# A change to a kernel

A Trainium2 kernel in raw Bass. Each change is traced through the code before it is run; then its result is given, and at the end why.

## The inputs

From the reference program:

~~~python
D_MODEL = 1024
BATCH = 1
SEQ = 256
DEPTH = 2
GRID_W = 64
HEAD_DIM = 128
ATTN_WIDTH = D_MODEL
N_HEADS = ATTN_WIDTH // HEAD_DIM
N_KV_HEADS = 2
GROUP = N_HEADS // N_KV_HEADS
KV_WIDTH = N_KV_HEADS * HEAD_DIM
Q_BLOCK = 128
ROPE_THETA = 10000.0
ROPE_HALF = HEAD_DIM // 2
POOL_WINDOWS = (2, 4, 8, 16)
N_POOL_GROUPS = 4
POOL_WIDTH = D_MODEL // 2
POOL_GROUP_DIM = POOL_WIDTH // N_POOL_GROUPS
IN_COLS = ATTN_WIDTH + 2 * KV_WIDTH + POOL_WIDTH + 2 * D_MODEL
N_PEER_HEADS = 8
PEER_QUERY_DIM = 512
SUBKEY_DIM = PEER_QUERY_DIM // 2
N_KEYS = 128
N_EXPERTS = N_KEYS * N_KEYS
PEER_TOPK = 16
TOKEN_BLOCK = 128
N_ADA = 6
EPS = 1e-6
DEPTH_2 = 4
N_MIXERS = 3
HEAD_DIM_2 = 64
ROT_DIM = HEAD_DIM_2 // 4
ROPE_THETA_2 = 500000.0
NORM_EPS = 1e-6
D_FF = 4 * D_MODEL
DIFF_HEADS = D_MODEL // (2 * HEAD_DIM_2)
DIFF_QK_WIDTH = DIFF_HEADS * 2 * HEAD_DIM_2
DIFF_V_DIM = 2 * HEAD_DIM_2
DIFF_IN = 2 * DIFF_QK_WIDTH + DIFF_HEADS * DIFF_V_DIM
DENSE_Q_BLOCK = 128
MOBA_TOPK = 3
def setup_inputs(seed=0):
    out = dict(first_inputs(seed))
    for name, value in second_inputs(seed + 1).items():
        if name != "x":
            out[name + "_2"] = value
    return out
def setup_inputs(seed=0):
    import zlib
    import numpy as np
    out = dict(_drawn_inputs(seed))
    spreads = {}
    factors = {'q_norm_w': 8.0,
     'k_norm_w': 8.0,
     'pool_scale': 2.972,
     'mlp_norm_g_2': 3.204,
     'diff_lam_q2_2': 4.059,
     'diff_subln_g_2': 3.852,
     'swa_b_in_2': 25.668,
     'swa_sinks_2': 18.377,
     'final_norm_g_2': 7.86}
    for name, (base, spread) in spreads.items():
        noise = np.random.default_rng([zlib.crc32(name.encode()), seed]).standard_normal(out[name].shape)
        drawn = base * np.exp(spread * noise) if base else spread * noise
        out[name] = __import__('jax').numpy.asarray(drawn.astype(out[name].dtype))
    for name, factor in factors.items():
        out[name] = (out[name] * factor).astype(out[name].dtype)
    return out
~~~

## The kernel

This version passes the check below. Parts that the changes do not touch are left out, as marked.

~~~python
from contextlib import ExitStack
import concourse.bass as bass
import numpy as np
from concourse import mybir
F32 = mybir.dt.float32
F32R = mybir.dt.float32r
I32 = mybir.dt.int32
U32 = mybir.dt.uint32
ALU = mybir.AluOpType
ACT = mybir.ActivationFunctionType
AX = mybir.AxisListType.X
P = 128
D = 1024
S = 256
NT = S // P
KC = D // P
UC = 512
RING = 4
RING2 = 2
NPC = 4
# ... lines 21 to 23 left out
HD1 = 128
# ... lines 25 to 27 left out
NKEY = 128
NEXP = NKEY * NKEY
TOPK = 16
GB = 8
# ... lines 32 to 45 left out
COFF = {}
CW = 0
# ... lines 48 to 50 left out
CRES = COFF["m8"][0]
def const_table():
    t = np.zeros((P, CW), np.float32)
    def put(name, a):
        lo, hi = COFF[name]
# ... lines 56 to 69 left out
    for w in POOL_WINDOWS:
        lo = np.clip(tok - w // 2, 0, S)
# ... lines 72 to 108 left out
class Counts:
    def __init__(self, ring=RING):
        self.ring = ring
        self.unit = 0
# ... lines 113 to 119 left out
        self.out = 0
        self.slot = [0] * ring
    def next_slot(self):
        s = self.unit % self.ring
# ... lines 124 to 132 stand in the diff
        "expert_u", "expert_v", "final_norm_w"]
INS2 = ["positions_2", "attn_norm_g_2", "mlp_norm_g_2", "diff_w_in_2", "diff_w_out_2",
        "diff_lam_q1_2", "diff_lam_k1_2", "diff_lam_q2_2", "diff_lam_k2_2", "diff_subln_g_2",
        "moba_w_in_2", "moba_w_out_2", "swa_w_in_2", "swa_b_in_2", "swa_sinks_2", "swa_w_out_2",
        "mlp_w_up_2", "mlp_w_down_2", "final_norm_g_2"]
def program(nc, T, out):
    with ExitStack() as ctx:
        def sb(name, shape, dt=F32):
            return ctx.enter_context(nc.sbuf_tensor(name, shape, dt))
        def sem(name):
            return ctx.enter_context(nc.semaphore(name))
        ctx.enter_context(nc.allow_non_contiguous_dma(reason="small parameter vectors"))
        const = sb("const", [P, CRES])
        def cst(name):
            lo, hi = COFF[name]
            return const[:, lo:hi]
# ... lines 149 to 155 left out
        proj = sb("proj", [P, NT, 4096])
        ring_at = nc.sbuf_base
        ring = sb("ring", [P, RING, KC, UC])
        vbuf_at = nc.sbuf_base
        vbuf = sb("vbuf", [P, GB, D])
        rowb = sb("rowb", [P, 2, D])
        prow = sb("prow", [P, P])
        pcol = sb("pcol", [P, P])
        modc = sb("modc", [P, 48])
        cact = sb("cact", [P, KC])
        aff = sb("aff", [P, 4, KC])
        wrow = sb("wrow", [P, 4, P])
# ... lines 168 to 193 left out
        lin = ctx.enter_context(nc.psum_tensor("lin", [P, 4, 512], F32))
        psT = ctx.enter_context(nc.psum_tensor("psT", [P, 2, 512], F32))
        psS = ctx.enter_context(nc.psum_tensor("psS", [P, 2, 512], F32))
# ... lines 197 to 211 left out
        ring3 = ring[:, 3, :, :].rearrange("p k n -> p (k n)")
        ring2 = ring[:, 2, 2:8, :].rearrange("p k n -> p (k n)")
        pr1 = pr[:, :, :, :].rearrange("p a b s -> p (a b s)")
        def vrow(i):
            if i < 8:
                return vbuf[:, i, :]
            if i < 12:
                return ring3[:, (i - 8) * D:(i - 7) * D]
            return ring2[:, (i - 12) * D:(i - 11) * D] if i < 15 else pr1
        def idx_at(cb):
            return psS[:, 0, 32 * (cb % 2):32 * (cb % 2) + TOPK]
        def w_at(cb):
# ... lines 224 to 229 stand in the diff
        def split_tensor(name, shape, at):
            return nc.alloc_sbuf_tensor_at(name, shape, F32R, offset=at)
        ws = split_tensor("weights_split", [P, NPC, 2, D], ring_at + 2 * 4 * KC * UC)
        xh = split_tensor("xT_high", [P, KC, S], xT_at)
        xl = split_tensor("xT_low", [P, KC, S], vbuf_at + 2 * 4 * D)
        a_s = split_tensor("act_split", [P, 2, 2, 4 * S], proj_at)
        def rl(b):
            return proj[:, 1, b * 1024:(b + 1) * 1024]
        def raw_piece(slot, p, kind, w):
            if kind == "block":
                return ring[:, slot, :, p * P:(p + 1) * P]
            return ring[:, slot, :, :].rearrange("p k n -> p (k n)")[:, p * w:(p + 1) * w]
        def part(p, which, kind, w):
# ... lines 243 to 248 stand in the diff
        x_ready = sem("x_ready")
        n_sq = sem("norm_squares")
        n_rec = sem("norm_reciprocal")
        n_rstd = sem("norm_rstd")
        xn_ready = sem("xn_ready")
        tr_done = sem("transposed")
        tr_used = sem("transposes_copied")
        lin_done = sem("linear_done")
        lin_used = sem("linear_copied")
        p_tr = sem("params_transposed")
        p_col = sem("params_in_columns")
        s_cact = sem("c_activated")
        s_ada = sem("ada_done")
        acc_ready = sem("ada_partial_sums_ready")
# ... lines 263 to 278 left out
        sk_ld = [sem(f"sub_keys_loaded{i}") for i in range(2)]
# ... lines 280 to 313 left out
        achain = sem("act_step")
        pchain = sem("pool_step")
        s_out = sem("output_stored")
# ... lines 317 to 324 stand in the diff
                   idx_ready, u_free, v_free, h_ready, gate_ready, gelu_ready,
                   s_m8, ri_ready, it_done, it_used, rw_ready, wt_done, wst_ready,
                   rl_done, a_done, dchain, achain]]
# ... lines 328 to 331 left out
        def layer_end(eng, l):
            eng.sem_inc(arrive, 1)
            wait_loop(eng, go, l + 1)
# ... lines 335 to 353 stand in the diff
                sp.dma_start(prow[0:48, :], T["ada_b"][l].rearrange("(r j) -> r j", j=P)).then_inc(s_par, 16)
                sp.dma_start(prow[48:56, :], T["norm_mix_w"][l].rearrange("(r j) -> r j", j=P)).then_inc(s_par, 16)
# ... lines 356 to 370 stand in the diff
                for n in range(2):
                    unit(C, cols_of(T["w_attn_o"][l], n * UC, UC), (lin_done, n + 9))
                for n in range(2):
                    unit(C, cols_of(T["w_out"][l], n * UC, UC), (lin_done, n + 13))
                def head_loads(h, j, first):
                    if first:
                        sp.wait_ge(lin_done, 9 + j)
                    else:
                        wait_loop(sp, q_done, h - 1)
                    sp.dma_start(ring[:, j, :, :], cols_of(T["w_query"][l], h * UC, UC)
                                 if isinstance(h, int) else
                                 T["w_query"][l].rearrange("(k p) (h n) -> h p k n", p=P, n=UC)[h]).then_inc(ld[j], 16)
                    if first:
                        sp.wait_ge(lin_done, 13)
# ... lines 385 to 394 stand in the diff
                sp.wait_ge(x_ready, 2)
                wait_loop(sp, arrive, 4 * l + 4, alone=True)
                for group in cleared:
                    for s in group:
                        sp.sem_clear(s)
                sp.sem_inc(go, 1)
            C = Counts(RING2)
            sp.dma_start(rowb[:, 0, :], T["final_norm_w"].rearrange("(a d) -> a d", a=1).to_broadcast([P, D])).then_inc(s_par, 16)
            sp.dma_start(rowb[:, 1, :], T["final_norm_g_2"].rearrange("(a d) -> a d", a=1).to_broadcast([P, D])).then_inc(s_par, 16)
            sp.dma_start(prow[0:32, :], T["attn_norm_g_2"].rearrange("l (r j) -> (l r) j", j=P)).then_inc(s_par, 16)
            sp.dma_start(prow[32:64, :], T["mlp_norm_g_2"].rearrange("l (r j) -> (l r) j", j=P)).then_inc(s_par, 16)
            sp.dma_start(posi[:, :], T["positions_2"].rearrange("a (t p) -> p (a t)", p=P)).then_inc(s_par, 16)
            sp.dma_start(wrow[:, 0:2, :], T["diff_subln_g_2"].rearrange("(a l) d -> a l d", a=1).to_broadcast([P, 2, P])).then_inc(s_par, 16)
            sp.dma_start(sinks[:, :], T["swa_sinks_2"].to_broadcast([P, 16])).then_inc(s_par, 16)
            sp.dma_start(bias_row[:, 0:SWA_IN], T["swa_b_in_2"].to_broadcast([P, SWA_IN])).then_inc(s_par, 16)
            for i, m in enumerate(MIXERS2):
                slot = i // 3
                if m is DIFF:
                    if slot:
                        sp.wait_ge(lam_x, 1)
                    for v, name in enumerate(("q1", "k1", "q2", "k2")):
                        sp.dma_start(lamv[:, v, :], T[f"diff_lam_{name}_2"][slot:slot + 1, :].to_broadcast([P, HD2])).then_inc(lam_e, 16)
# ... lines 417 to 419 left out
                def unit2(src, kc=KC, cols=UC):
                    slot, _ = C.next_slot()
                    if C.unit > RING2:
                        sp.wait_ge(lo_ready, NPC * (C.unit - RING2))
                    dst = ring[:, slot, :, :].rearrange("p k n -> p (k n)")[:, 0:kc * cols]
                    sp.dma_start(dst.rearrange("p (k n) -> p k n", k=kc), src).then_inc(ld[slot], 16)
# ... lines 426 to 434 left out
                with sp.Fori(0, 3) as r:
                    for k, src in enumerate((down[2 * r], up[2 * r + 2], down[2 * r + 1], up[2 * r + 3])):
# ... lines 437 to 439 left out
                        sp.dma_start(dst.rearrange("p (k n) -> p k n", k=KC if k % 2 else 4), src).then_inc(ld[at], 16)
# ... lines 441 to 444 left out
            sp.wait_ge(xn_ready, 2)
# ... lines 446 to 448 left out
        def _(pe):
            def tr_group(C, srcs):
                if C.tr >= 2:
                    pe.wait_ge(tr_used, C.tr - 1)
                for n, src in enumerate(srcs):
                    mm = pe.transpose(psT[:, C.tr % 2, n * P:(n + 1) * P], src, ident)
                mm.then_inc(tr_done, 1)
# ... lines 456 to 459 left out
            def norm(C):
                C.norm += 1
                C.xn += 2
                pe.wait_ge(xn_ready, C.xn)
                tr_all(C, xn)
            def linear(C, lhs, kc, rhs, cols):
                pair = 2 * (C.lin % 2)
                if C.lin >= 2:
                    pe.wait_ge(lin_used, C.lin - 1)
                for t in range(NT):
                    for k in range(kc):
                        mm = pe.matmul(lin[:, pair + t, 0:cols], lhs[:, k, t * P:(t + 1) * P], rhs[:, k, :],
                                       start=(k == 0), stop=(k == kc - 1))
                C.lin += 1
                return mm.then_inc(lin_done, 1)
            def linear_units(C, lhs, n, cols=UC):
                for _ in range(n):
                    slot, landed = C.next_slot()
                    pe.wait_ge(ld[slot], landed)
                    w = ring[:, slot, :, :].rearrange("p k n -> p (k n)")[:, 0:KC * cols].rearrange("p (k n) -> p k n", k=KC)
                    linear(C, lhs, KC, w, cols)
            def attention(C, m):
                pe.wait_ge(lin_used, C.lin)
                tr0 = C.tr
                if C.tr:
                    pe.wait_ge(tr_used, C.tr)
# ... lines 486 to 494 left out
                pe.wait_ge(tr_used, C.tr)
                for i in range(m.nsub + 4):
                    if i < m.nsub:
                        g = C.sc + i
                        qb, kb, lo, hi = m.score_operands(i)
                        if g >= 2:
                            pe.wait_ge(sc_used, g - 1)
                        for t in range(NT):
                            n = m.keys(t)
                            mm = pe.matmul(psS[:, g % 2, t * S:t * S + n], qkT[lo:hi, qb, t * P:(t + 1) * P],
                                           qkT[lo:hi, kb, 0:n], start=True, stop=True)
                        mm.then_inc(sc_done, 1)
                    o = m.head_at(i, 2)
                    if o is not None:
# ... lines 509 to 512 left out
                        for n, (kt, t) in enumerate(m.blocks()):
                            mm = pe.transpose(psT[:, g % 2, n * P:(n + 1) * P],
                                              pr[:, g % 2, t, kt * P:(kt + 1) * P], ident)
                        mm.then_inc(pt_done, 1)
# ... lines 517 to 521 left out
            def values(C, m, o):
# ... lines 523 to 528 left out
                for t in range(NT):
                    mine = [(n, kt) for n, (kt, tt) in enumerate(m.blocks()) if tt == t]
                    for n, kt in mine:
                        mm = pe.matmul(lin[:, g % 2, t * m.width:(t + 1) * m.width],
# ... lines 533 to 540 stand in the diff
                    mm = pe.matmul(row[n], ones, acc, start=True, stop=True)
                else:
                    for j in range(4):
                        mm = pe.matmul(psS[:, 0, 4 * n + j:4 * n + j + 1], acc[:, j * P:(j + 1) * P], ones[:, 0:1],
# ... lines 545 to 558 stand in the diff
                for n in range(8):
                    slot, landed = UNIT_AT["in", n]
                    pe.wait_ge(ld[slot], landed)
                    linear(C, xT, KC, ring[:, slot, :, :], UC)
                    for a in {0: [4], 1: [5], 2: [6], 6: [7], 7: [8, 9]}.get(n, []):
                        ada_sum(a)
# ... lines 565 to 568 left out
                for g in range(NPG):
                    for kt in range(NT):
                        lo = COFF["pool"][0] + (g * NT + kt) * S
                        mm = pe.matmul(psS[:, g // 2, (g % 2) * S:(g % 2 + 1) * S],
                                       proj[:, kt, 1536 + g * P:1536 + (g + 1) * P], const[:, lo:lo + S],
                                       start=(kt == 0), stop=(kt == NT - 1))
# ... lines 575 to 580 stand in the diff
                mm.then_inc(pl_mm, 1)
                ada_sum(11)
                pe.wait_ge(tok_ready, 1)
                tr_all(C, tokb)
                pe.wait_ge(tr_used, C.tr)
                for n in range(2):
# ... lines 587 to 596 stand in the diff
                for n in range(2):
# ... lines 598 to 603 stand in the diff
                def query(h, j, first):
                    wait_loop(pe, sk_ld[j], 16 if isinstance(h, int) and h < 2 else (h - j) * 8 + 16)
                    if not (isinstance(h, int) and h == 0):
                        wait_loop(pe, ps_used, h)
                        wait_loop(pe, q_used, h)
                        wait_loop(pe, sk_used, h)
                    for q in range(2):
                        for c in range(2):
                            mm = pe.transpose(psT[:, 0, (2 * q + c) * NKEY:(2 * q + c + 1) * NKEY],
                                              skn[:, j, q, c * P:(c + 1) * P], ident)
                    mm.then_inc(sk_done, 1)
                    wait_loop(pe, ld[j], (h - j) * 8 + 16 * (qbase + 1))
                    for b in (2, 3, 0, 1):
                        if b == 0:
                            wait_loop(pe, sk_used, h + 1)
                        for k in range(KC):
                            mm = pe.matmul(psT[:, b // 2, (b % 2) * S:(b % 2 + 1) * S], ring[:, j, k, b * P:(b + 1) * P],
                                           xT[:, k, :], start=(k == 0), stop=(k == KC - 1))
                    mm.then_inc(q_done, 1)
                    wait_loop(pe, q_used, h + 1)
                    for t in range(NT):
                        for q in range(2):
                            for c in range(2):
                                mm = pe.matmul(psS[:, 1, (2 * t + q) * NKEY:(2 * t + q + 1) * NKEY],
                                               qTx[:, 2 * q + c, t * P:(t + 1) * P], skT[:, 2 * q + c, :],
                                               start=(c == 0), stop=(c == 1))
                    mm.then_inc(ps_done, 1)
                def indices_by_pair(c, cb):
# ... lines 632 to 634 left out
                    pe.matmul(idx_at(cb), rep_i[:, cb % 2, :], cst("g16"), start=True, stop=True,
                              skip_group_check=True).then_inc(it_done, 1)
                def weights_by_pair(h, j, t, ahead=True):
# ... lines 638 to 642 left out
                    pe.matmul(w_at(cb), rep_w, cst("g16"), start=True, stop=True, skip_group_check=True).then_inc(wt_done, 1)
                def expert_sum(h, j, t, ahead=True):
# ... lines 645 to 647 left out
                    for s in range(NSET):
# ... lines 649 to 651 left out
                        for half in range(2):
                            for b in range(4):
                                mm = pe.matmul(lin[32 * b:32 * b + 32, 2 * half + t, :], wst[:, cb % 2, 4 * b + s, :],
                                               vrow(SETROWS * s + b)[:, half * 512:(half + 1) * 512], start=False, stop=False,
                                               skip_group_check=True)
                        mm.then_inc(v_free, 1)
# ... lines 658 to 661 left out
                pe.wait_ge(tr_used, C.tr)
                pe.wait_ge(lin_used, C.lin)
                for b in range(4):
                    mm = pe.matmul(lin[:, b, :], ident, cst("zero"), start=True, stop=False, skip_group_check=True)
# ... lines 666 to 680 left out
                for b in range(4):
                    mm = pe.matmul(lin[:, b, :], ident, cst("zero"), start=False, stop=True, skip_group_check=True)
# ... lines 683 to 693 left out
            def linear2(cols):
# ... lines 695 to 697 left out
                for p in range(NPC):
                    pe.wait_ge(lo_ready, NPC * C.unit + p + 1)
                    for t in range(NT):
                        for kk in range(2):
# ... lines 702 to 704 left out
                            mm = three(lin[:, pair + t, 0:cols], (xh[:, k, tok], xl[:, k, tok]), w,
# ... lines 706 to 716 left out
            for i, m in enumerate(MIXERS2):
# ... lines 718 to 737 left out
                def up(n, b, q0):
                    if not (isinstance(n, int) and n + ub < 2):
                        wait_loop(pe, rl_done, n + (ub - 1))
                    for p in range(NPC):
                        wait_loop(pe, lo_ready, q0 + (p + 1))
                        for k in range(KC):
                            w = [ws[:, p, q, k * P:(k + 1) * P] for q in range(2)]
                            mm = three((psT, psS)[b][:, p // 2, (p % 2) * S:(p % 2 + 1) * S], w,
                                       (xh[:, k, :], xl[:, k, :]), k == 0, k == KC - 1)
                        mm.then_inc(pc_used, 1)
                def down(n, b, q0):
                    wait_loop(pe, a_done, n + (ub + 1))
                    for p in range(NPC):
                        wait_loop(pe, lo_ready, q0 + (p + 1))
                        for t in range(NT):
                            a = [a_s[:, b, q, p * S + t * P:p * S + (t + 1) * P] for q in range(2)]
                            for half in range(2):
                                w = [ws[:, p, q, half * 512:(half + 1) * 512] for q in range(2)]
                                mm = three(lin[:, 2 * half + t, :], a, w, False, False)
                        mm.then_inc(pc_used, 1)
                def last_down(n, b, q0):
                    pe.wait_ge(a_done, n + (ub + 1))
                    for half in range(2):
                        for p in range(NPC):
                            pe.wait_ge(lo_ready, q0 + (p + 1))
                            for t in range(NT):
                                a = [a_s[:, b, q, p * S + t * P:p * S + (t + 1) * P] for q in range(2)]
                                w = [ws[:, p, q, half * 512:(half + 1) * 512] for q in range(2)]
                                mm = three(lin[:, 2 * half + t, :], a, w, False, p == NPC - 1)
                            if half == 1:
                                mm.then_inc(pc_used, 1)
                        if half == 0:
                            mm.then_inc(lin_done, 1)
# ... lines 771 to 783 left out
        def _(act):
            chain = [0]
            def link(ins):
                chain[0] += 1
                ins.then_inc(achain, 1)
                act.wait_ge(achain, chain[0])
            def norm(C):
                if C.x:
                    act.wait_ge(x_ready, C.x)
                n = C.norm
                for t in range(NT):
                    if t:
                        act.wait_ge(n_sq, 2 * n + 1)
                    elif n:
                        act.wait_ge(n_rstd, n)
                    act.activation(tokb[:, 0, :], x[:, t, :], ACT.Square, accum_out=st[:, t:t + 1]).then_inc(n_sq, 1)
                act.wait_ge(n_rec, n + 1)
                act.activation(st[:, 4:6], st[:, 2:4], ACT.Sqrt).then_inc(n_rstd, 1)
                C.norm += 1
                C.xn += 2
            def attention(C, m):
                for i in range(m.nsub + 2):
# ... lines 806 to 813 left out
                    if i < m.nsub:
# ... lines 815 to 832 left out
                        if m is SWA:
                            a = act.activation(st[:, 20 + 2 * (g % 2):22 + 2 * (g % 2)], st[:, 12 + 2 * (g % 2):14 + 2 * (g % 2)],
                                               ACT.Exp, bias=sinks[:, i:i + 1])
# ... lines 836 to 847 stand in the diff
                    pair = 2 * (C.lin % 2)
                    a = act.activation(proj[:, :, n * UC:(n + 1) * UC], lin[:, pair:pair + 2, :],
                                       ACT.Copy if n < 4 else ACT.Sigmoid)
                    a.then_inc(lin_used, 1)
# ... lines 852 to 855 left out
                attention(C, GQA)
                act.wait_ge(pl_mm, 1)
                act.wait_ge(pv_done, C.out)
# ... lines 859 to 864 stand in the diff
                C.x += 1
                act.wait_ge(tr_used, 4 + 5 + 4)
                norm(C)
# ... lines 868 to 900 left out
            def row_squares(C):
                act.wait_ge(x_ready, C.x)
                n = C.norm
                for t in range(NT):
                    if t:
                        act.wait_ge(n_sq, 2 * n + 1)
                    act.activation(tokb[:, 0, :], x[:, t, :], ACT.Square, accum_out=st[:, t:t + 1]).then_inc(n_sq, 1)
                C.norm += 1
            def row_rstd(C, i):
                act.wait_ge(n_rec, C.norm)
                act.activation(st[:, 4:6], st[:, 2:4], ACT.Sqrt).then_inc(n_rstd, 1)
                act.wait_ge(n_rstd, i + 2)
            def high_at(slot, landed, q0, kind, w, first=False):
                wait_loop(act, ld[slot], landed)
                for p in range(NPC):
                    if not first:
                        wait_loop(act, pc_used, q0 + (p + 1 - NPC))
                    act.activation(part(p, 0, kind, w), raw_piece(slot, p, kind, w), ACT.Copy).then_inc(hi_ready, 1)
# ... lines 919 to 922 left out
            def xT_high(C, gains):
                for k in range(0, KC, 2):
                    act.wait_ge(tr_done, C.tr + 1)
# ... lines 926 to 1001 left out
        def _(dve):
            chain = [0]
            def link(ins):
                chain[0] += 1
                ins.then_inc(dchain, 1)
                dve.wait_ge(dchain, chain[0])
# ... lines 1008 to 1010 left out
            def restart_chain():
                dve.sem_clear(dchain)
                chain[0] = 0
# ... lines 1014 to 1149 left out
            def probs(C, m, s):
# ... lines 1151 to 1159 left out
                for t in range(NT):
# ... lines 1161 to 1168 left out
                    else:
                        ins = dve.scalar_tensor_tensor(out=pr[:, o % 2, t, 0:n], in0=rope_t[:, 2 * (g % 2) + t, 0:n], scalar=rt,
                                                       in1=pr[:, o % 2, t, 0:n], op0=ALU.mult, op1=ALU.add)
# ... lines 1172 to 1175 left out
            def head_rms(src, heads, lo, ready):
                for t in range(NT):
                    for name, (a, n) in enumerate(heads):
                        sq = xn[:, t, 0:n * P]
                        link(dve.tensor_tensor(sq, src[:, t, a:a + n * P], src[:, t, a:a + n * P], ALU.mult))
                        link(dve.tensor_reduce(st[:, lo:lo + n], sq.rearrange("p (h d) -> p h d", d=P), AX, ALU.add))
                        lo += n
                r = st[:, 24:lo]
                link(dve.tensor_scalar(r, r, 1.0 / P, EPS, ALU.mult, ALU.add))
# ... lines 1185 to 1216 stand in the diff
                dve.wait_ge(p_tr, 1)
# ... lines 1218 to 1231 stand in the diff
                head_rms(proj, ((0, NQ1), (D, NKV1)), 24, 1)
                for t in range(NT):
                    for h in range(NQ1 + NKV1):
                        sl = proj[:, t, h * P:(h + 1) * P]
                        gain = wrow[:, 0 if h < NQ1 else 1, :]
# ... lines 1237 to 1240 left out
                    v = proj[:, t, 0:nh * P].rearrange("p (h r e f) -> p h r e f", r=2, e=2, f=32)
                    tmp = xn[:, :, :].rearrange("p t d -> p (t d)")
                    for r in range(2):
# ... lines 1244 to 1253 left out
                        link(dve.tensor_tensor(x2, tt[2], tt[3], ALU.add))
                for n in range(7, 10):
                    ada_unit(n)
# ... lines 1257 to 1259 left out
                dve.wait_ge(lin_used, C.lin)
# ... lines 1261 to 1263 left out
                for n in (10, 11):
                    ada_unit(n)
                for half in range(2):
# ... lines 1267 to 1272 stand in the diff
                    gc = (2048 if n < 2 else 3072) + (n % 2) * UC
                    for t in range(NT):
                        to = xn[:, t, cols] if n < 2 else tokb[:, t, cols]
                        link(dve.tensor_tensor(to, lin[:, pair + t, :], proj[:, t, gc:gc + UC], ALU.mult))
                    dve.sem_inc(lin_used, 1)
                    C.lin += 1
# ... lines 1279 to 1287 stand in the diff
                    link(dve.max_index(iu[:, 0:8], v[:, 0:8], src))
                    link(dve.match_replace(work, v[:, 0:8], src, -3e38))
                    link(dve.max(v[:, 8:16], work))
                    link(dve.max_index(iu[:, 8:16], v[:, 8:16], work))
                def topk(h, j, t):
                    cb = NT * j + t
                    restart_chain()
                    if t == 0:
                        wait_loop(dve, ps_done, h + 1)
                        link(dve.tensor_copy(topb[:, :, 0, :], psS[:, 1, :].rearrange("p (a n) -> p a n", n=NKEY)))
# ... lines 1298 to 1317 left out
                        link(dve.tensor_tensor(m(2 + q), down(posfl[:, q, :]), along(cst("iota")), ALU.is_equal))
# ... lines 1319 to 1335 left out
                def dots(h, j, t, ahead=True):
                    cb = NT * j + t
                    c = (h - j) * 2 + cb
                    for k in range(TOPK):
                        n = 16 * cb + k
                        wait_loop(dve, u_ld[n % GB], l * LANDED + (h - j) * 64 + 16 * (n // GB + 1))
                        dve.tensor_tensor_reduce(ubuf[:, n % GB, :], ubuf[:, n % GB, :], tokb[:, t, :], 1.0, 0.0,
                                                 ALU.mult, ALU.add, hdot[:, cb, k:k + 1]).then_inc(h_ready, 1)
# ... lines 1344 to 1585 left out
def kernel(**inputs):
# ... lines 1587 to 1590 left out
    for name in INS1 + INS2:
        a = np.ascontiguousarray(inputs[name])
        arrays[f"in_{name}"] = a
        tensors[name] = nc.dram_tensor(f"in_{name}", a.shape, mybir.dt.from_np(a.dtype), kind="ExternalInput").ap()
    arrays["in_consts"] = const_table()
    tensors["consts"] = nc.dram_tensor("in_consts", (P, CW), F32, kind="ExternalInput").ap()
# ... lines 1597 to 1600 left out
~~~

## The check

Each version is built for the chip and then run in the instruction-level simulator with its race detector on. The run must end, and the outputs must be finite and agree with the reference within bounds. A version can fail by a data race, a semaphore race, a deadlock, NaN or inf, wrong values, a read of memory that it has not written, or a refusal by the build. The simulator fills memory that was never written with NaN and refuses most reads of bytes that still belong to an earlier tile. The race detector takes semaphore waits and drains, with what follows from them, as order. Queue order serves between TensorE's matmuls and transposes, except in the row-tile case below; on another engine it does not order a compute instruction's write after an earlier compute instruction's read, whatever the distance. It also counts as data races, when nothing orders them, two engines on one PSUM bank and 32-partition quadrant, reads included; two matmuls from different row tiles of one tiling mode into one bank and quadrant; and two Pool instructions in which different Q7 cores both read or both write the same 16 partitions, the cores being counted from each operand's start partition. A wait on an engine's compute instruction covers its earlier compute instructions. Most reads of SBUF or PSUM bytes last written under another tensor's name are refused, padding included.

## Change 1, to the kernel above

~~~diff
--- before.py
+++ after.py
@@ -124,9 +124,9 @@
         self.unit += 1
         self.slot[s] += 1
         return s, 16 * self.slot[s]
-FIRST_UNITS = ([("ada", n) for n in range(4)]
-               + [("in", 0), ("ada", 4), ("in", 1), ("ada", 5), ("in", 2), ("ada", 6), ("in", 3), ("in", 4),
+FIRST_UNITS = ([("in", 0), ("ada", 4), ("in", 1), ("ada", 5), ("in", 2), ("ada", 6), ("in", 3), ("in", 4),
                   ("ada", 7), ("in", 5), ("ada", 8), ("in", 6), ("in", 7), ("ada", 9), ("ada", 10), ("ada", 11)])
+NMIX = 4
 UNIT_AT = {u: (i % RING, 16 * (i // RING + 1)) for i, u in enumerate(FIRST_UNITS)}
 INS1 = ["x", "c", "ada_w", "ada_b", "norm_mix_w", "w_in", "q_norm_w", "k_norm_w", "w_attn_o",
         "pool_mix_w", "pool_scale", "w_pool_o", "w_out", "norm_ffn_w", "w_query", "sub_keys",
@@ -224,6 +224,9 @@
             return psS[:, 0, 32 * (cb % 2) + 16:32 * (cb % 2) + 32]
         mixw = vbuf[:, 7, 512:1024].rearrange("p (g n) -> p g n", g=NPG)
         ones = vbuf[:, 7, 0:P]
+        mix_at = [[proj[:, t, 0:4 * UC].rearrange("p (k n) -> p k n", n=UC) for t in range(2)],
+                  [vbuf[:, 4 + 2 * t:6 + 2 * t, :].rearrange("p b (k n) -> p (b k) n", n=UC) for t in range(2)]]
+        mix_sums = modc[:, 0:4 * NMIX]
         ada_acc = rope_t[:, :, :].rearrange("p (a b) n -> p a (b n)", a=2)
         sc2 = xn[:, :, :].rearrange("p t (b n) -> p (t b) n", n=256)
         bias_row = vbuf[:, 0:2, :].rearrange("p a d -> p (a d)")
@@ -243,6 +246,12 @@
             a = ws[:, p, which, 0:w]
             return a.rearrange("p (k n) -> p k n", k=KC) if kind == "block" else a
         s_const = sem("const_loaded")
+        s_c = sem("c_loaded")
+        s_wide = sem("wide_params_loaded")
+        pre_ld = [sem(f"first_mix_unit_loaded{i}") for i in range(NMIX)]
+        pre_acc = sem("first_mix_partial_sums_ready")
+        pre_sum = sem("first_mix_sums_done")
+        mix_ld = [sem(f"next_mix_slot_loaded{i}") for i in range(2)]
         s_par = sem("params_loaded")
         s_poolw = sem("pool_weights_loaded")
         ld = [sem(f"ring_slot_loaded{i}") for i in range(RING)]
@@ -317,8 +326,8 @@
         arrive = sem("layer_arrived")
         go = sem("layer_go")
         waits_met = sem("waits_met")
-        cleared = [ld, sk_ld, [s_par, s_poolw, x_ready, n_sq, n_rec, n_rstd,
-                   xn_ready, tr_done, tr_used, lin_done, lin_used, p_tr, p_col, s_cact, s_ada,
+        cleared = [ld, sk_ld, mix_ld, [s_par, s_wide, s_poolw, x_ready, n_sq, n_rec, n_rstd,
+                   xn_ready, tr_done, tr_used, lin_done, lin_used, p_tr, p_col, s_ada,
                    acc_ready, qk_ready, hn_sq, hn_rs, sc_done, sc_used, sm_max,
                    ex_done, pn_done, pt_copied, pt_done, pv_done, pv_used, pl_mm, pl_cp, tok_ready,
                    merged_ready, sk_done, sk_used, q_done, q_used, ps_done, ps_used,
@@ -335,19 +344,25 @@
         block = ctx.enter_context(nc.Block())
         @block.sync
         def _(sp):
-            sp.dma_start(const[:, :], T["consts"][:, 0:CRES]).then_inc(s_const, 16)
-            sp.dma_start(x[:, :, :], T["x"][0].rearrange("(t p) d -> p t d", p=P)).then_inc(s_const, 16)
             used = []
             def unit(C, src, used_up, kc=KC, cols=UC):
                 n = C.unit
                 slot, _ = C.next_slot()
                 if n >= RING:
                     sp.wait_ge(*used[n - RING])
+                else:
+                    sp.wait_ge(pre_acc, n + 1)
                 used.append(used_up)
                 dst = ring[:, slot, :, :].rearrange("p k n -> p (k n)")[:, 0:kc * cols]
                 sp.dma_start(dst.rearrange("p (k n) -> p k n", k=kc), src).then_inc(ld[slot], 16)
             def cols_of(w, lo, n):
                 return w.rearrange("(k p) n -> p k n", p=P)[:, :, lo:lo + n]
+            sp.dma_start(cact[:, :], T["c"].rearrange("a (k p) -> p (a k)", p=P)).then_inc(s_c, 16)
+            for n in range(NMIX):
+                if n == 2:
+                    sp.dma_start(x[:, :, :], T["x"][0].rearrange("(t p) d -> p t d", p=P)).then_inc(s_const, 16)
+                sp.dma_start(ring[:, n, :, :], cols_of(T["ada_w"][0], n * UC, UC)).then_inc(pre_ld[n], 16)
+            sp.dma_start(const[:, :], T["consts"][:, 0:CRES]).then_inc(s_const, 16)
             with sp.Fori(0, DEPTH) as l:
                 C = Counts()
                 used.clear()
@@ -356,15 +371,16 @@
                 sp.dma_start(prow[56:64, :], T["norm_ffn_w"][l].rearrange("(r j) -> r j", j=P)).then_inc(s_par, 16)
                 sp.dma_start(prow[64:72, :], T["c"].rearrange("a (r j) -> (a r) j", j=P)).then_inc(s_par, 16)
                 sp.dma_start(prow[72:76, :], T["pool_scale"][l].rearrange("(r j) -> r j", j=P)).then_inc(s_par, 16)
-                sp.dma_start(wrow[:, 0, :], T["q_norm_w"][l].rearrange("(a d) -> a d", a=1).to_broadcast([P, HD1])).then_inc(s_par, 16)
-                sp.dma_start(wrow[:, 1, :], T["k_norm_w"][l].rearrange("(a d) -> a d", a=1).to_broadcast([P, HD1])).then_inc(s_par, 16)
-                sp.dma_start(mixw[:, :, :], T["pool_mix_w"][l].rearrange("g c d -> c g d")).then_inc(s_par, 16)
-                for g in range(2):
-                    lo = (3 * g + 2) * D
-                    sp.dma_start(rowb[:, g, :], T["ada_b"][l][lo:lo + D].rearrange("(a d) -> a d", a=1).to_broadcast([P, D])).then_inc(s_par, 16)
-                for kind, n in FIRST_UNITS:
+                for i, (kind, n) in enumerate(FIRST_UNITS):
+                    if i == 2:
+                        sp.dma_start(wrow[:, 0, :], T["q_norm_w"][l].rearrange("(a d) -> a d", a=1).to_broadcast([P, HD1])).then_inc(s_wide, 16)
+                        sp.dma_start(wrow[:, 1, :], T["k_norm_w"][l].rearrange("(a d) -> a d", a=1).to_broadcast([P, HD1])).then_inc(s_wide, 16)
+                        sp.dma_start(mixw[:, :, :], T["pool_mix_w"][l].rearrange("g c d -> c g d")).then_inc(s_wide, 16)
+                        for g in range(2):
+                            lo = (3 * g + 2) * D
+                            sp.dma_start(rowb[:, g, :], T["ada_b"][l][lo:lo + D].rearrange("(a d) -> a d", a=1).to_broadcast([P, D])).then_inc(s_wide, 16)
                     if kind == "ada":
-                        unit(C, cols_of(T["ada_w"][l], n * UC, UC), (acc_ready, n + 1))
+                        unit(C, cols_of(T["ada_w"][l], n * UC, UC), (acc_ready, n - NMIX + 1))
                     else:
                         unit(C, cols_of(T["w_in"][l], n * UC, UC), (lin_done, n + 1))
                 sp.dma_start(poolw, T["w_pool_o"][l].rearrange("(k p) n -> p k n", p=P)).then_inc(s_poolw, 16)
@@ -385,10 +401,16 @@
                     else:
                         wait_loop(sp, sk_done, h - 1)
                     sp.dma_start(skn[:, j, :, :], T["sub_keys"][l].rearrange("h q n d -> h n q d")[h]).then_inc(sk_ld[j], 16)
+                sp.wait_ge(s_ada, 8)
+                for n in range(NMIX):
+                    if n >= 2:
+                        sp.wait_ge(acc_ready, 8 + n - 1)
+                    for t in range(2):
+                        sp.dma_start(mix_at[n % 2][t], cols_of(T["ada_w"][1 - l], n * UC, UC)[:, 4 * t:4 * t + 4, :]).then_inc(mix_ld[n % 2], 16)
+                    if n < 2:
+                        head_loads(n, n, True)
                 sp.wait_ge(p_tr, 1)
                 sp.dma_start(m8[:, :], T["consts"][:, CRES:CW]).then_inc(s_m8, 16)
-                head_loads(0, 0, True)
-                head_loads(1, 1, True)
                 with sp.Fori(1, PH // 2) as hp:
                     for j in range(2):
                         head_loads(2 * hp + j, j, False)
@@ -533,8 +555,15 @@
                                        probsT[:, n * P:(n + 1) * P], proj[:, kt, a:b],
                                        start=(kt == 0), stop=(kt == mine[-1][1]))
                 mm.then_inc(pv_done, 1)
+            def mix_sum(n, ready, done):
+                acc = ada_acc[:, n % 2, :]
+                pe.wait_ge(*ready)
+                for j in range(4):
+                    mm = pe.matmul(psS[:, 0, 256 + 4 * n + j:256 + 4 * n + j + 1], acc[:, j * P:(j + 1) * P],
+                                   cst("iota")[:, 1:2], start=True, stop=True, skip_group_check=True)
+                mm.then_inc(done, 1)
             def ada_sum(n):
-                pe.wait_ge(acc_ready, n + 1)
+                pe.wait_ge(acc_ready, n - NMIX + 1)
                 acc = ada_acc[:, n % 2, :]
                 row = {4: psS[:, 1, :], 5: psT[:, 1, :], 10: lin[:, 2, :], 11: lin[:, 3, :]}
                 if n in row:
@@ -545,14 +574,14 @@
                                        start=True, stop=True)
                 mm.then_inc(s_ada, 1)
             pe.wait_ge(s_const, 32)
+            for n in range(NMIX):
+                mix_sum(n, (pre_acc, n + 1), pre_sum)
             with pe.Fori(0, DEPTH) as l:
                 C = Counts()
                 for _ in FIRST_UNITS:
                     C.next_slot()
-                pe.wait_ge(s_par, 160)
+                pe.wait_ge(s_par, 80)
                 pe.transpose(psT[:, 0, 0:76], prow[0:76, :], ident[0:76, 0:76]).then_inc(p_tr, 1)
-                for n in range(4):
-                    ada_sum(n)
                 C.tr = 0
                 norm(C)
                 pe.wait_ge(tr_used, C.tr)
@@ -575,6 +604,7 @@
                 mm.then_inc(pl_mm, 1)
                 ada_sum(10)
                 pe.wait_ge(pl_cp, 1)
+                pe.wait_ge(s_wide, 80)
                 for g in range(NPG):
                     mm = pe.matmul(psS[:, g // 2, (g % 2) * S:(g % 2 + 1) * S], mixw[:, g, :], mT[:, g, :],
                                    start=True, stop=True)
@@ -587,10 +617,12 @@
                     slot, landed = C.next_slot()
                     pe.wait_ge(ld[slot], landed)
                     linear(C, xT, KC, ring[:, slot, :, :], UC)
+                mix_sum(0, (acc_ready, 9), s_ada)
                 pe.wait_ge(pl_cp, 2)
                 pe.wait_ge(s_poolw, 16)
                 for n in range(2):
                     linear(C, mixT, 4, poolw[:, :, n * UC:(n + 1) * UC], UC)
+                mix_sum(1, (acc_ready, 10), s_ada)
                 pe.wait_ge(merged_ready, 1)
                 tr_all(C, xn)
                 pe.wait_ge(tr_used, C.tr)
@@ -598,6 +630,8 @@
                     slot, landed = C.next_slot()
                     pe.wait_ge(ld[slot], landed)
                     linear(C, xT, KC, ring[:, slot, :, :], UC)
+                for n in range(2, NMIX):
+                    mix_sum(n, (acc_ready, 9 + n), s_ada)
                 norm(C)
                 pe.wait_ge(tr_used, C.tr)
                 qbase = C.slot[0]
@@ -836,12 +870,12 @@
                         a.then_inc(ex_done, 1)
                 C.sc += m.nsub
                 C.out += m.nout
+            act.wait_ge(s_c, 16)
+            act.activation(cact[:, :], cact[:, :], ACT.Silu).then_inc(s_cact, 1)
             act.wait_ge(s_const, 32)
             with act.Fori(0, DEPTH) as l:
                 C = Counts()
                 chain[0] = 0
-                act.wait_ge(p_col, 1)
-                act.activation(cact[:, :], pcol[:, 64:72], ACT.Silu).then_inc(s_cact, 1)
                 norm(C)
                 for n in range(8):
                     act.wait_ge(lin_done, C.lin + 1)
@@ -859,6 +893,7 @@
                 act.activation(mT.rearrange("p a s -> p (a s)"), psS[:, :, :].rearrange("p b n -> p (b n)"), ACT.Copy).then_inc(pl_cp, 1)
                 act.wait_ge(pl_mm, 2)
                 act.wait_ge(pt_done, C.out)
+                act.wait_ge(p_col, 1)
                 for g in range(NPG):
                     a = act.activation(mixT[:, g, :], psS[:, g // 2, (g % 2) * S:(g % 2 + 1) * S], ACT.Copy, scale=pcol[:, 72 + g:73 + g])
                 a.then_inc(pl_cp, 1)
@@ -1185,32 +1220,48 @@
                 link(dve.reciprocal(r, r))
                 dve.sem_inc(hn_sq, 1)
                 dve.wait_ge(hn_rs, ready)
+            def partial_sums(acc, w, ready):
+                link(dve.tensor_scalar(acc, w[0], cact[:, 0:1], None, ALU.mult))
+                for k in range(1, KC):
+                    ins = dve.scalar_tensor_tensor(out=acc, in0=w[k], scalar=cact[:, k:k + 1], in1=acc,
+                                                   op0=ALU.mult, op1=ALU.add)
+                    if k < KC - 1:
+                        link(ins)
+                ins.then_inc(ready, 1)
             def ada_unit(n):
                 slot, landed = UNIT_AT["ada", n]
                 dve.wait_ge(ld[slot], landed)
-                if n >= 2:
-                    dve.wait_ge(s_ada, n - 1)
-                acc = ada_acc[:, n % 2, :]
-                link(dve.tensor_scalar(acc, ring[:, slot, 0, :], cact[:, 0:1], None, ALU.mult))
-                for k in range(1, KC):
-                    ins = dve.scalar_tensor_tensor(out=acc, in0=ring[:, slot, k, :], scalar=cact[:, k:k + 1], in1=acc,
-                                                   op0=ALU.mult, op1=ALU.add)
-                    if k < KC - 1:
-                        link(ins)
-                ins.then_inc(acc_ready, 1)
+                if n - NMIX >= 2:
+                    dve.wait_ge(s_ada, n - NMIX - 1)
+                partial_sums(ada_acc[:, n % 2, :], [ring[:, slot, k, :] for k in range(KC)], acc_ready)
+            def next_mix_unit(n):
+                dve.wait_ge(mix_ld[n % 2], 32 * (n // 2 + 1))
+                dve.wait_ge(s_ada, 8 + n - 1)
+                partial_sums(ada_acc[:, n % 2, :], [mix_at[n % 2][k // 4][:, k % 4, :] for k in range(KC)], acc_ready)
             def mod_columns(a, w):
                 lo = 24 * a
-                dve.wait_ge(s_ada, 6 * a + 4)
-                link(dve.tensor_tensor(modc[:, lo:lo + 16], psS[:, 0, lo:lo + 16], pcol[:, lo:lo + 16], ALU.add))
+                if a:
+                    dve.wait_ge(s_ada, 6)
+                sums = psS[:, 0, lo:lo + 16] if a else mix_sums[:, :]
+                link(dve.tensor_tensor(modc[:, lo:lo + 16], sums, pcol[:, lo:lo + 16], ALU.add))
                 link(dve.tensor_scalar(aff[:, a, :], modc[:, lo + 8:lo + 16], 1.0, None, ALU.add))
                 link(dve.tensor_tensor(aff[:, a, :], aff[:, a, :], pcol[:, w:w + 8], ALU.mult))
             def gate_row(a, half, src):
-                dve.wait_ge(s_ada, 6 * a + 5 + half)
+                dve.wait_ge(s_ada, 6 * a + 1 + half)
                 row = rowb[:, a, half * UC:(half + 1) * UC]
                 link(dve.tensor_tensor(row, row, src, ALU.add))
-            dve.wait_ge(s_const, 32)
             dve.memset(base_f[:, :], 0.0).then_inc(pchain, 1)
             dve.wait_ge(pchain, 1)
+            dve.wait_ge(s_cact, 1)
+            for n in range(NMIX):
+                dve.wait_ge(pre_ld[n], 16)
+                if n >= 2:
+                    dve.wait_ge(pre_sum, n - 1)
+                partial_sums(ada_acc[:, n % 2, :], [ring[:, n, k, :] for k in range(KC)], pre_acc)
+            dve.wait_ge(s_const, 32)
+            dve.wait_ge(pre_sum, NMIX)
+            link(dve.tensor_copy(mix_sums[:, :], psS[:, 0, 256:256 + 4 * NMIX]))
+            restart_chain()
             with dve.Fori(0, DEPTH) as l:
                 C = Counts()
                 chain[0] = 0
@@ -1218,14 +1269,12 @@
                 link(dve.memset(ones, 1.0))
                 dve.tensor_copy(pcol[:, 0:76], psT[:, 0, 0:76]).then_inc(p_col, 1)
                 dve.wait_ge(p_col, 1)
-                dve.wait_ge(s_cact, 1)
-                for n in range(4):
-                    ada_unit(n)
                 mod_columns(0, 48)
                 norm(C)
                 tr_all(C, aff[:, 0, :], modc[:, 0:8])
                 for n in range(4, 7):
                     ada_unit(n)
+                dve.wait_ge(s_wide, 80)
                 gate_row(0, 0, psS[:, 1, :])
                 gate_row(0, 1, psT[:, 1, :])
                 dve.wait_ge(lin_used, 3)
@@ -1267,6 +1316,8 @@
                     gate_row(1, half, lin[:, 2 + half, :])
                 tr_all(C)
                 for n in range(4):
+                    if n < 2:
+                        next_mix_unit(n)
                     dve.wait_ge(lin_done, C.lin + 1)
                     pair = 2 * (C.lin % 2)
                     cols = slice((n % 2) * UC, (n % 2 + 1) * UC)
@@ -1279,9 +1330,13 @@
                 link(dve.tensor_tensor(xn[:, :, :], xn[:, :, :], tokb[:, :, :], ALU.add))
                 dve.sem_inc(merged_ready, 1)
                 tr_all(C)
+                for n in range(2, NMIX):
+                    next_mix_unit(n)
                 residual(C, rowb[:, 0, :])
                 norm(C)
                 tr_all(C, aff[:, 1, :], modc[:, 24:32])
+                dve.wait_ge(s_ada, 8 + NMIX)
+                link(dve.tensor_copy(mix_sums[:, :], psS[:, 0, 256:256 + 4 * NMIX]))
                 dve.sem_inc(u_free, GB)
                 def top16(src, work, n, v, iu):
                     link(dve.max(v[:, 0:8], src))
~~~

### Trace

1. Hunks in order.
 - FIRST_UNITS loses ada 0..3; NMIX = 4; 16 units remain.
 - New views: `mix_at[0]` on proj[:, t, 0:2048], `mix_at[1]` on vbuf rows 4..7, `mix_sums` on modc[:, 0:16].
 - New semaphores: s_c, s_wide, pre_ld, pre_acc, pre_sum, mix_ld. `cleared` gains mix_ld and s_wide and loses s_cact.
 - SP: c, four ada units, x and const load before the loop; wide parameters move after the first two units; four next-layer units load after `sp.wait_ge(s_ada, 8)`, with `head_loads` among them.
 - PE: `mix_sum` writes psS bank 0, columns 256..271, before the loop and at three places in it; `ada_sum` waits are rebased.
 - ACT: Silu once, before the loop; a p_col wait before the scaled copy.
 - DVE: `partial_sums`, `next_mix_unit`, rebased counts, a copy of psS[:, 0, 256:272] into `mix_sums`.

2. Is the prologue sound? SP loads units into slots 0..3, pre_ld[n] = 16. DVE waits `s_cact` 1, then `pre_ld[n]`; for n = 2 it waits `pre_sum` 1, so ada_acc half 0 has been read. PE waits pre_acc n+1 and writes four columns per n, 256..271. The column operand `cst("iota")[:, 1:2]` is const data, covered by `pe.wait_ge(s_const, 32)`; its table lines are left out, but its role in `is_equal` against positions suggests 1.0. DVE waits pre_sum 4 and copies 16 columns from PSUM, a legal VectorE read. Each prologue read has its producer's wait.

3. Do the first ring loads overwrite slots still being read? `unit` takes `sp.wait_ge(pre_acc, n + 1)` for n < 4, which follows the last DVE read of slot n. In trip 1 the value 4 persists, because pre_acc is never cleared; then `arrive` 4 and the end of the layer give the order. No overwrite here.

4. Counts in the layer. `ada_unit` 4..11 raises acc_ready to 1..8; `ada_sum(n)` waits n-3 and raises s_ada to 8 at n = 11. For n = 6, DVE waits s_ada 1, the sum of unit 4: same half, correct. `mod_columns(1)` waits 6, sums 4..9. `gate_row(1, 0)` waits 7 and `gate_row(1, 1)` waits 8. The rebased numbers agree.

5. Is `mix_at` memory free at s_ada 8? `ada_sum(11)` follows the pool matmuls on proj 1536:2048 and the matmuls reading mixw in vbuf row 7, and is itself the last use of `ones`. The printed PE readers are therefore earlier. Whether other left-out views use vbuf rows 4..6 is not visible.

6. Order of `mix_sum(0)` against ACT. PE issues the mixw matmuls into psS banks 0 and 1, increments pl_mm, and later runs `mix_sum(0, (acc_ready, 9), s_ada)` before `pe.wait_ge(pl_cp, 2)`. ACT reads psS[:, g // 2, ...] for mixT and only then raises pl_cp to 2. Bank 0 columns 256..259 belong to g = 1. What orders ACT's read first? PE's waits in between are acc_ready 8, tok_ready, tr_used, lin_used 7 and 8, ld, and acc_ready 9. The lin_used counts come from ACT's earlier copies; acc_ready 9 comes from DVE. No printed one follows ACT's mixT copy. DVE lines around the attention are left out and could carry a pl_cp wait. The Trainium skill's PSUM page says two engines on one bank and quadrant collide, reads included, so this is a serious suspicion, open only through those lines.

7. Can SP deliver the next-layer units in time? SP by hand, trip 0:
 - s_ada reaches 8; n = 0: two DMAs, mix_ld[0] = 32.
 - Still n = 0: `if n < 2: head_loads(n, n, True)`. Inside: `sp.wait_ge(lin_done, 9 + j)` = 9, the ring load, then `if first: sp.wait_ge(lin_done, 13)`, before the skn load.
 - Only after that does n = 1 issue its two DMAs on mix_ld[1].
 So SP needs lin_done 13 before unit 1 is loaded.

8. What is lin_done 13? Eight `in` linears give 1..8, attn_o 9 and 10, pool 11 and 12, w_out 13 and 14. SP's own `(lin_done, n + 9)` and `(lin_done, n + 13)` give the same numbering.

9. DVE in its gate loop: n = 0 runs `next_mix_unit(0)` (mix_ld[0] 32, s_ada 7: met), acc_ready 9, then lin_done 9, the gate, lin_used 9. At n = 1 it runs `next_mix_unit(1)` first: `dve.wait_ge(mix_ld[1], 32)`. Nothing raises mix_ld[1] to 32 but SP's n = 1 loads. DVE stops with lin_used at 9.

10. PE: linears 9 and 10 wait lin_used 7 and 8 and run; `mix_sum(0)` gets acc_ready 9. The first pool linear, C.lin = 10, waits lin_used 9: met, lin_done 11. The next, C.lin = 11, waits lin_used 10, which DVE gives only after its n = 1 gate. PE stops at lin_done 11. Even past it, `mix_sum(1, (acc_ready, 10), s_ada)` would block before the w_out linears.

11. Is there a way out of the cycle? SP waits lin_done 13 from PE; PE waits lin_used 10 from DVE; DVE waits mix_ld[1] from SP. ACT's lin_used increments are the eight `in` copies; it does not serve gates. Before the change the head loads ran with no DVE work that lin_done 13 needs depending on later SP issues, so the 13 wait was harmless. The cycle closes in trip 0 for any timing.

12. Remaining places. `next_mix_unit(2)` and `(3)` wait mix_ld 64 after acc_ready 9 and 10, consistent if reached. `T["ada_w"][1 - l]` gives 1 then 0, in bounds. `mix_sums` is rewritten after its only printed readers, `mod_columns(0)` and the shift columns of the first norm.

13. Weighing: the cycle of steps 7 to 11 rests wholly on printed lines and holds on every schedule. The bank conflict of step 6 would come slightly earlier in time, but depends on left-out DVE waits. The forecast is that the run stops in the first layer with SP, PE and DVE waiting on each other; a race report on psS bank 0 is the main alternative.

Verdict before the run: it deadlocks (chance of passing: 3 in 100).

### Result

The version failed with a data race.

~~~text
PsumBankConflict: PSUM bank conflict (core 0): PE WRITE(psS) and the earlier Activation READ(psS) both use PSUM bank 6, partitions 0-31, and nothing orders them: the earlier instruction is Activation instruction #40 and engine PE is only synchronized with Activation instructions through #38.
Prior Instruction I-7400 : ACT Activation out=[dt.float32@pr_set+256:[[1024, 128], [1, 256]]] in=[dt.float32@psS_set+256:[[1024, 128], [1, 256]], 0, dt.float32@pcol_set+73:[[128, 128], [1, 1]], 0] func=ActivationFunctionType.Copy 
Current Instruction I-1172 :  PE Matmult wait:S[ada_partial_sums_ready]>=9 out=[dt.float32@psS_set+256:[[1024, 128], [1, 1]]] in=[dt.float32@const_set+3977:[[4136, 128], [1, 1]], dt.float32@rope_t_set:[[1024, 128], [1, 128]]] start_tensor_calc=True stop_tensor_calc=True tile_size=(128, 128) tile_position=(0, 0) 
~~~

## Trying a fix

Step 6 found the race: `mix_sum(0)`, waiting only for `acc_ready` 9, writes psS+256 unordered against Activation #40; PE is synchronized through #38. It must follow `pl_cp` 2. Steps 7 to 11 hold a separate deadlock: loads for n = 1 must precede the `lin_done` 13 wait.

~~~diff
--- before.py
+++ after.py
@@ -408,6 +408,6 @@
                     for t in range(2):
                         sp.dma_start(mix_at[n % 2][t], cols_of(T["ada_w"][1 - l], n * UC, UC)[:, 4 * t:4 * t + 4, :]).then_inc(mix_ld[n % 2], 16)
-                    if n < 2:
-                        head_loads(n, n, True)
+                for n in range(2):
+                    head_loads(n, n, True)
                 sp.wait_ge(p_tr, 1)
                 sp.dma_start(m8[:, :], T["consts"][:, CRES:CW]).then_inc(s_m8, 16)
@@ -618,6 +618,6 @@
                     pe.wait_ge(ld[slot], landed)
                     linear(C, xT, KC, ring[:, slot, :, :], UC)
+                pe.wait_ge(pl_cp, 2)
                 mix_sum(0, (acc_ready, 9), s_ada)
-                pe.wait_ge(pl_cp, 2)
                 pe.wait_ge(s_poolw, 16)
                 for n in range(2):
~~~

The `pl_cp` 2 wait covers all four ACT copies from psS before the sum. SP now issues all mix loads first; its `acc_ready` 9 and 10 waits need no head load, so the cycle opens. Counts and SBUF totals stay unchanged. The remaining risk is an overlap of `mix_at` or `ada_acc` with a view in left-out lines, which these faults could have hidden; passing is more likely than not. Chance of passing: 77 in 100.

The patched version passed the check.

The pass confirms that the two moves together remove the race and leave no deadlock; neither was run alone, and the patched version was not run on a chip. Both faults are cured. What it gives up is the early issue of the first `w_query` load: it now also stands behind all the mix loads and SP's `acc_ready` 9 and 10 waits, although it needs only lin_done 9. The second `w_query` load already stood behind the wait for lin_done 13 in the first `head_loads` call.

## Why change 1 failed

The rule for the race comes from the check and the Trainium skill's PSUM page: two engines must be ordered on one bank and quadrant, reads included. Before the change nothing printed wrote psS between the mixw matmuls and PE's wait for `pl_cp` 2, so that wait, placed just before the pool linears, also came early enough for psS.

The second rule is that an engine must not wait, ahead of a load, for progress that needs that load. Before the change the printed DVE gates needed no load that SP issues behind its wait for lin_done 13.

A chip could be harmed. By the PSUM page, overlapping accesses raise `PSUM_COLLISION` and return wrong data, and an early write would also replace pool values bound for `mixT`. Whether they overlap in practice was not run.

The trace in hindsight. Step 6 found the pair and named the bank, then left it "open only through those lines", meaning waits in unprinted DVE code. Step 13 ranked the cycle first as certain. Step 10 already showed the order: "`mix_sum(0)` gets acc_ready 9" and runs before PE stops at the second pool linear. The write with no printed order after ACT's read therefore comes before the stop. The printed `pe.wait_ge(pl_cp, 2)` directly after `mix_sum(0)` is the wait for that copy, and none of the waits that step 6 listed replaces it.

Steps 7 to 11 recount correctly. That second fault was never reported by a run, since the race is reported earlier. The patched version lacks it: both `head_loads` calls, with the wait for 13, stand after all four mix loads.

To carry over. When a change adds an access to a PSUM bank and quadrant that another engine also reads or writes, check that waits, directly or through other engines, order the two accesses. Rank an unordered access that must execute before a deadlock's stopping point ahead of the deadlock.
